# A change to a kernel

A Trainium2 kernel in Tile for eight cores. Each change is traced through the code before it is run; then its result is given, and at the end why.

## The inputs

From the reference program:

~~~python
D_MODEL = 1024
BATCH = 1
SEQ = 1024
DEPTH = 1
CHUNK = 64
N_META = 16
N_SB_HEADS = 8
SB_HEAD_DIM = 64
SB_WIDTH = N_SB_HEADS * SB_HEAD_DIM
CONV_CHANNELS = 512
CONV_KERNEL = 31
MIX_WIDTH = SB_WIDTH + CONV_CHANNELS
IN_COLS = 3 * SB_WIDTH + 2 * CONV_CHANNELS
D_FF = ((8 * D_MODEL // 3 + 255) // 256) * 256
QUERY_BLOCK = 128
EPS = 1e-6
kernel_name = "hybrid_stickbreak_conformer_conv_block"
_drawn_inputs = setup_float32
def setup_float32(seed: int = 0) -> dict:
    key = jax.random.key(0)
    ks = jax.random.split(key, 16)
    f32 = jnp.float32
    nrm = lambda k, shape, s: jax.random.normal(k, shape, f32) * s
    return {
        "x": jax.random.normal(ks[0], (BATCH, SEQ, D_MODEL), f32),
        "meta_tokens": nrm(ks[1], (N_META, D_MODEL), 1.0),
        "mix_norm_g": 1.0 + nrm(ks[2], (DEPTH, D_MODEL), 0.02),
        "w_in": nrm(ks[3], (DEPTH, D_MODEL, IN_COLS), D_MODEL ** -0.5),
        "conv_dw_w": nrm(ks[4], (DEPTH, CONV_KERNEL, CONV_CHANNELS), CONV_KERNEL ** -0.5),
        "conv_dw_b": nrm(ks[5], (DEPTH, CONV_CHANNELS), 0.02),
        "conv_ln_g": 1.0 + nrm(ks[6], (DEPTH, CONV_CHANNELS), 0.02),
        "conv_ln_b": nrm(ks[7], (DEPTH, CONV_CHANNELS), 0.02),
        "w_out": nrm(ks[8], (DEPTH, MIX_WIDTH, D_MODEL), MIX_WIDTH ** -0.5),
        "ffn_norm_g": 1.0 + nrm(ks[9], (DEPTH, D_MODEL), 0.02),
        "w_gate": nrm(ks[10], (DEPTH, D_MODEL, D_FF), D_MODEL ** -0.5),
        "w_up": nrm(ks[11], (DEPTH, D_MODEL, D_FF), D_MODEL ** -0.5),
        "w_down": nrm(ks[12], (DEPTH, D_FF, D_MODEL), D_FF ** -0.5),
        "final_norm_g": 1.0 + nrm(ks[13], (D_MODEL,), 0.02),
    }
def setup_float32(seed=0):
    import zlib
    import numpy as np
    out = dict(_drawn_inputs(seed))
    spreads = {}
    factors = {'mix_norm_g': 4.137,
     'conv_dw_b': 3.813,
     'conv_ln_g': 15.863,
     'conv_ln_b': 36.056,
     'ffn_norm_g': 4.37,
     'final_norm_g': 20.543}
    for name, (base, spread) in spreads.items():
        noise = np.random.default_rng([zlib.crc32(name.encode()), seed]).standard_normal(out[name].shape)
        drawn = base * np.exp(spread * noise) if base else spread * noise
        out[name] = __import__('jax').numpy.asarray(drawn.astype(out[name].dtype))
    for name, factor in factors.items():
        out[name] = (out[name] * factor).astype(out[name].dtype)
    return out
def setup_inputs():
    return {k: jnp.asarray(v).astype(jnp.bfloat16) for k, v in setup_float32(0).items()}
~~~

## The kernel

This version passes the check below.

~~~python
import concourse.bass as bass
import concourse.tile as tile
from concourse import mybir
from concourse.kernels.custom_comms.mesh import (
    tile_mesh_allgather_device,
    tile_mesh_alltoall_device,
)
BF = mybir.dt.bfloat16
F32 = mybir.dt.float32
AF = mybir.ActivationFunctionType
OP = mybir.AluOpType
GROUPS = [list(range(8))]
EPS = 1e-6
D = 1024
KT = 8
NT = 1040
FF = 2816
NEG = -1.0e30
def input_shard_spec():
    ax = ("core_a", "core_b", "hbm")
    return {
        "x": (None, ax, None),
        "conv_dw_w": (None, None, ax),
        "conv_dw_b": (None, ax),
    }
def kernel(tc, ins, outs):
    nc = tc.nc
    out = outs[0]
    x = ins["x"][0]
    meta = ins["meta_tokens"]
    SZ = 190 * 1024
    with tc.sbuf_pool(name="s", bufs=1) as sp:
        WG, WU, WD, WO = 0, 45056, 90112, 135168
        R2 = WO + 16384
        class Region:
            def __init__(self, base, end):
                self.at, self.end = base, end
            def size(self, shape, dt):
                n = 1
                for k in shape[1:]:
                    n *= k
                n *= 4 if dt == F32 else 2
                return -(-n // 32) * 32
            def tile(self, shape, dt, name):
                n = self.size(shape, dt)
                t = sp.tile(shape, dt, name=name, offset=self.at, bufs=1)
                self.at += n
                assert self.at <= self.end, (name, self.at)
                return t
            def ring(self, shape, dt, name, bufs):
                n = self.size(shape, dt)
                base = self.at
                self.at += n * bufs
                assert self.at <= self.end, (name, self.at)
                cnt = [0]
                def get():
                    i = cnt[0]
                    cnt[0] += 1
                    return sp.tile(shape, dt, name=f"{name}_{i}", offset=base + (i % bufs) * n)
                return get
        C = Region(R2, SZ)
        xown = C.tile([128, D], BF, "xown")
        ident = C.tile([128, 128], BF, "ident")
        ones = C.tile([128, 1], BF, "ones")
        mhalf = C.tile([128, 1], F32, "mhalf")
        scr = C.tile([128, 2], F32, "scr")
        gfb = C.tile([128, 8], BF, "gfb")
        gf = C.tile([128, 8], F32, "gf")
        lng = C.tile([128, 4], BF, "lng")
        lnb = C.tile([128, 4], BF, "lnb")
        lngf = C.tile([128, 4], F32, "lngf")
        lnbf = C.tile([128, 4], F32, "lnbf")
        gm = C.tile([128, KT], BF, "gm")
        glb = C.tile([128, D], BF, "glb")
        apk = C.tile([128, 8, 128], BF, "apk")
        cmx = C.tile([128, 4, 128], BF, "cmx")
        R3 = C.at
        B = Region(R3, SZ)
        A = Region(WD, WD + 45056)
        hmA = B.tile([128, 4, 128], BF, "hmA")
        hmB = B.tile([128, 4, 128], BF, "hmB")
        hallA = B.tile([128, 8, 4, 128], BF, "hallA")
        hallB = B.tile([128, 8, 4, 128], BF, "hallB")
        win = B.tile([128, KT, 5, 64], BF, "win")
        hmeta = B.tile([128, KT, 16], BF, "hmeta")
        sgring = B.ring([64, 512], F32, "sg", 2)
        mt = B.tile([16, D], BF, "mt")
        mxs = B.tile([16, D], BF, "mxs")
        print("proj end", B.at, SZ, flush=True)
        junk = sp.tile([128, D], BF, name="junk", offset=WD + 32000)
        xs = sp.tile([128, D], BF, name="xs", offset=WD + 34048)
        qT = A.tile([64, D], BF, "qT")
        kT = A.tile([64, NT], BF, "kT")
        vsb = A.tile([128, 9, 64], BF, "vsb")
        U = A.tile([128, 15 + NT // 2], BF, "U")
        sw = A.tile([128, 16, 2, 64], BF, "sw")
        mask = A.tile([128, 128], BF, "mask")
        i2 = A.tile([128, 64], BF, "i2")
        dw = A.tile([31, 2, 64], BF, "dw")
        w2 = A.tile([128, 32], BF, "w2")
        dwb = A.tile([128, 1], BF, "dwb")
        dwbf = A.tile([128, 1], F32, "dwbf")
        sm = A.tile([128, 8], F32, "sm")
        sm2 = A.tile([128, 8], F32, "sm2")
        st6 = A.tile([128, 6], F32, "st6")
        mv = A.tile([128, 4], F32, "mv")
        omring = A.ring([128, NT + 1], F32, "om", 2)
        wring = A.ring([128, NT], BF, "w", 2)
        wTring = A.ring([128, 9, 128], BF, "wT", 2)
        apay = A.tile([64, 8, 128], BF, "apay")
        cpay = A.tile([64, 8, 128], BF, "cpay")
        crecv = A.tile([64, 8, 128], BF, "crecv")
        cn = A.tile([128, 512], BF, "cn")
        ysg = A.tile([128, 4, 128], BF, "ysg")
        yv = A.tile([128, 4, 128], BF, "yv")
        print("att end", A.at, WD + 45056, flush=True)
        wo = sp.tile([128, KT, D], BF, name="wo", offset=WO)
        wg = sp.tile([128, KT, FF], BF, name="wg", offset=WG)
        wu = sp.tile([128, KT, FF], BF, name="wu", offset=WU)
        chunks = [(i * 512, min(512, FF - i * 512)) for i in range(6)]
        with tc.psum_pool(name="pa", bufs=2) as pp:
            def rstd(dst, tmp, src, n):
                nc.gpsimd.tensor_scalar(tmp, src, EPS, None, op0=OP.add)
                nc.gpsimd.tensor_tensor(out=dst, in0=tmp, in1=mhalf[:n], op=OP.pow)
            wos = ins["w_out"][0].rearrange("(kt p) n -> p kt n", p=128)
            wgs = ins["w_gate"][0].rearrange("(kt p) n -> p kt n", p=128)
            wus = ins["w_up"][0].rearrange("(kt p) n -> p kt n", p=128)
            wlist = []
            for kt in (4, 5, 6, 7, 0, 1, 2, 3):
                wlist.append((wo[:, kt], wos[:, kt], wo[:, kt, 0:1]))
            for (o, n) in chunks:
                for dst, src in ((wg, wgs), (wu, wus)):
                    step = 2 if n == 512 else 4
                    for k in range(0, KT, step):
                        wlist.append((dst[:, k : k + step, o : o + n], src[:, k : k + step, o : o + n], dst[:, k, o : o + 1]))
            wpos = [0]
            def weights(upto):
                for d, s, _ in wlist[wpos[0] : upto]:
                    nc.sync.dma_start(out=d, in_=s)
                wpos[0] = max(wpos[0], upto)
            def hold(src):
                g = wlist[wpos[0]][2]
                nc.vector.tensor_copy(g[0 : src.shape[0]], src)
            with tc.manual_schedule():
                nc.sync.dma_start(out=xown[:], in_=x[:, :])
                nc.scalar.dma_start(out=mt[:], in_=meta[:, :])
                nc.scalar.dma_start(out=gm[:], in_=ins["mix_norm_g"][0].rearrange("(kt p) -> p kt", p=128), allow_slow_non_contiguous=True)
                pid = nc.sync.partition_id()
                win_src = ins["w_in"][0].rearrange("(kt p) (f e) -> p kt f e", p=128, f=5)
                for f in range(5):
                    nc.sync.dma_start(out=win[:, :, f], in_=win_src[:, :, f, bass.ds(pid * 64, 64)])
                nc.vector.memset(scr[:], 0.0)
                nc.vector.memset(mhalf[:], -0.5)
                nc.vector.memset(ones[:], 1.0)
                nc.vector.memset(mask[:], 0.0)
                nc.vector.memset(w2[:], 0.0)
                nc.vector.memset(U[:, 0:15], 0.0)
                nc.scalar.activation(scr[:, 1:2], scr[:, 0:1], AF.Sigmoid)
                nc.gpsimd.memset(ident[:], 1.0)
                nc.gpsimd.affine_select(ident[:], ident[:], pattern=[[1, 128]], compare_op=OP.is_equal, fill=0.0, base=0, channel_multiplier=-1)
                for k in range(2):
                    nc.gpsimd.dma_start(out=dw[:, k], in_=ins["conv_dw_w"][0])
                dwb_src = ins["conv_dw_b"][0].rearrange("(c o) -> c o", o=1)
                nc.gpsimd.dma_start(out=dwb[0:64], in_=dwb_src, allow_slow_non_contiguous=True)
                nc.scalar.activation(junk[:], xown[:], AF.Square, scale=1.0 / 32.0, accum_out=sm[:, 0:1])
                nc.scalar.activation(junk[:16], mt[:], AF.Square, scale=1.0 / 32.0, accum_out=sm2[:16, 0:1])
                rstd(sm[:, 2:3], sm[:, 1:2], sm[:, 0:1], 128)
                hp = pp.tile([128, KT, 128], BF, name="hp", tag="tp", bufs=2)
                for half, dst in enumerate((hmA, hmB)):
                    s = slice(half * 512, half * 512 + 512)
                    nc.vector.tensor_scalar(xs[:, s], xown[:, s], sm[:, 2:3], None, op0=OP.mult)
                    for kt in range(half * 4, half * 4 + 4):
                        nc.tensor.transpose(hp[:, kt], xs[:, kt * 128 : (kt + 1) * 128], ident[:])
                for half, dst in enumerate((hmA, hmB)):
                    nc.vector.tensor_copy(dst[:], hp[:, half * 4 : half * 4 + 4])
                with tc.collective(replica_groups=GROUPS, shared_outs=[hallA[:], hallB[:]], sems=2) as cc:
                    s0, s1 = cc.sems
                    cc.remote_dma_broadcast_einops(hallA[:].rearrange("p r k t -> p r (k t)"), hmA[:].rearrange("p k t -> p (k t)"), remote_sem=s0, repeat="R p f -> S p R f")
                    cc.remote_dma_broadcast_einops(hallB[:].rearrange("p r k t -> p r (k t)"), hmB[:].rearrange("p k t -> p (k t)"), remote_sem=s1, repeat="R p f -> S p R f")
                    hold(hmB[:, 0, 0:1])
                    rstd(sm2[:16, 2:3], sm2[:16, 1:2], sm2[:16, 0:1], 16)
                    for f in range(2):
                        nc.vector.tensor_tensor(out=win[:, :, f], in0=win[:, :, f], in1=gm[:].unsqueeze(2).broadcast_to([128, KT, 64]), op=OP.mult)
                    nc.vector.tensor_scalar(mxs[:], mt[:], sm2[:16, 2:3], None, op0=OP.mult)
                    mp = pp.tile([128, KT, 16], BF, name="mp", tag="av", bufs=2)
                    for kt in range(KT):
                        nc.tensor.transpose(mp[:, kt], mxs[:, kt * 128 : (kt + 1) * 128], ident[:16, :16])
                    wt = pp.tile([128, 32], BF, name="wt", tag="av", bufs=2)
                    nc.tensor.transpose(wt[:, 0:31], dw[:].rearrange("j a c -> j (a c)"), ident[0:31, 0:31])
                    nc.vector.tensor_copy(hmeta[:], mp[:])
                    nc.vector.tensor_copy(i2[0:64], ident[0:64, 0:64])
                    nc.vector.tensor_copy(i2[64:128], ident[64:128, 64:128])
                    nc.vector.tensor_copy(w2[0:64, 1:32], wt[0:64, 0:31])
                    nc.vector.tensor_copy(w2[64:128, 0:31], wt[64:128, 0:31])
                    for f in range(2, 5):
                        nc.vector.tensor_tensor(out=win[:, :, f], in0=win[:, :, f], in1=gm[:].unsqueeze(2).broadcast_to([128, KT, 64]), op=OP.mult)
                    weights(14)
                    nc.gpsimd.affine_select(mask[:], mask[:], pattern=[[-1, 128]], compare_op=OP.is_gt, fill=NEG, base=0, channel_multiplier=1)
                    for p2 in range(2):
                        st = 1 - p2
                        w2v = w2[:].rearrange("p (d two) -> p d two", two=2)[:, :, st : st + 1]
                        nc.gpsimd.tensor_tensor(
                            out=sw[:, :, p2, :],
                            in0=i2[:].unsqueeze(1).broadcast_to([128, 16, 64]),
                            in1=w2v.broadcast_to([128, 16, 64]),
                            op=OP.mult,
                        )
                    nc.gpsimd.dma_start(out=dwb[64:128], in_=dwb_src, allow_slow_non_contiguous=True)
                    nc.gpsimd.dma_start(out=lng[:], in_=ins["conv_ln_g"][0].rearrange("(j p) -> p j", p=128), allow_slow_non_contiguous=True)
                    nc.gpsimd.dma_start(out=lnb[:], in_=ins["conv_ln_b"][0].rearrange("(j p) -> p j", p=128), allow_slow_non_contiguous=True)
                    nc.gpsimd.dma_start(out=gfb[:], in_=ins["ffn_norm_g"][0].rearrange("(kt p) -> p kt", p=128), allow_slow_non_contiguous=True)
                    nc.gpsimd.dma_start(out=glb[:], in_=ins["final_norm_g"].rearrange("(o n) -> o n", o=1).broadcast_to([128, D]))
                    cc.wait_inc(s0, 16, acquire=[hallA[:]])
                    cc.wait_inc(s1, 16, acquire=[hallB[:]])
            def hseg(kt, g):
                src = hallA if kt < 4 else hallB
                return src[:, 4 * g : 4 * g + 4, kt % 4, :]
            def htile(kt, r):
                src = hallA if kt < 4 else hallB
                return src[:, r, kt % 4, :]
            def wcol(kt, f):
                return win[:, kt, f : f + 2].rearrange("p a b -> p (a b)")
            mq = pp.tile([128, 3, 64], F32, name="mq", tag="av", bufs=2)
            for kt in range(KT):
                nc.tensor.matmul(mq[:, 0, 0:16], lhsT=wcol(kt, 0), rhs=hmeta[:, kt], start=kt == 0, stop=kt == KT - 1)
            for kt in range(KT):
                nc.tensor.matmul(mq[:16, 1, :], lhsT=hmeta[:, kt], rhs=win[:, kt, 2], start=kt == 0, stop=kt == KT - 1)
            for kt in range(KT):
                nc.tensor.matmul(mq[:, 2, 0:16], lhsT=wcol(kt, 3), rhs=hmeta[:, kt], start=kt == 0, stop=kt == KT - 1)
            nc.vector.tensor_copy(kT[:, 0:16], mq[64:128, 0, 0:16])
            nc.vector.tensor_copy(vsb[:16, 0], mq[:16, 1, :])
            def gate(src, n, s0):
                sg = sgring()
                nc.scalar.activation(sg[:, :n], src[64:128], AF.Sigmoid)
                for p in range(2):
                    nc.vector.tensor_tensor(
                        out=U[p * 64 : (p + 1) * 64, 15 + s0 : 15 + s0 + n // 2],
                        in0=src[0:64].rearrange("c (s two) -> c s two", two=2)[:, :, p],
                        in1=sg[:, :n].rearrange("c (s two) -> c s two", two=2)[:, :, p],
                        op=OP.mult,
                    )
            gate(mq[:, 2, 0:16], 16, 0)
            qk = [pp.tile([128, 512], F32, name=f"qk{g}", tag="mm", bufs=2) for g in range(2)]
            for kh in range(2):
                for g in range(2):
                    for kt in range(kh * 4, kh * 4 + 4):
                        nc.tensor.matmul(qk[g][:], lhsT=wcol(kt, 0), rhs=hseg(kt, g), start=kt == 0, stop=kt == KT - 1)
            for g in (1, 0):
                nc.vector.tensor_copy(kT[:, 16 + 512 * g : 528 + 512 * g], qk[g][64:128])
                nc.scalar.copy(qT[:, 512 * g : 512 * g + 512], qk[g][0:64])
            def project_v():
                vp = pp.tile([128, 8, 64], F32, name="vp", tag="mm", bufs=2)
                for r in range(8):
                    for kt in range(KT):
                        nc.tensor.matmul(vp[:, r], lhsT=htile(kt, r), rhs=win[:, kt, 2], start=kt == 0, stop=kt == KT - 1)
                nc.scalar.copy(vsb[:, 1:9], vp[:])
            def project_conv(g):
                cc_ = pp.tile([128, 512], F32, name="cc", tag="mm", bufs=2)
                for kt in range(KT):
                    nc.tensor.matmul(cc_[:], lhsT=wcol(kt, 3), rhs=hseg(kt, g), start=kt == 0, stop=kt == KT - 1)
                gate(cc_[:], 512, 8 + 256 * g)
            st = {}
            def scores(i):
                W = 144 + 128 * i
                nch = -(-W // 512)
                om = omring()
                st[i] = om
                cb = [W * c // nch for c in range(nch + 1)]
                nc.vector.memset(om[:, W : W + 1], 1.0)
                for c in reversed(range(nch)):
                    a, b = cb[c], cb[c + 1]
                    z = pp.tile([128, 512], F32, name="z", tag="z", bufs=2)
                    last = c == nch - 1
                    nc.tensor.matmul(z[:, : b - a], lhsT=qT[:, 128 * i : 128 + 128 * i], rhs=kT[:, a:b], start=True, stop=not last)
                    if last:
                        nc.tensor.matmul(z[:, b - a - 128 : b - a], lhsT=ident[:], rhs=mask[:], start=False, stop=True)
                    nc.scalar.activation(om[:, a:b], z[:, : b - a], AF.Sigmoid, scale=-0.125)
            def sticks(i):
                W = 144 + 128 * i
                om = st[i]
                omr = om[:, 0:W][:, ::-1]
                nc.vector.tensor_tensor_scan(out=omr, data0=omr, data1=omr, initial=1.0, op0=OP.mult, op1=OP.bypass)
                w = wring()
                st[i] = w
                nc.vector.tensor_tensor(out=w[:, :W], in0=om[:, 1 : W + 1], in1=om[:, 0:W], op=OP.subtract)
            def values(i):
                w = st[i]
                tp = pp.tile([128, KT, 128], BF, name="tpw", tag="tp", bufs=2)
                for j in range(i + 1):
                    nc.tensor.transpose(tp[:, j], w[:, 16 + 128 * j : 144 + 128 * j], ident[:])
                wT = wTring()
                nc.scalar.copy(wT[:, 0 : i + 1], tp[:, 0 : i + 1])
                tm = pp.tile([16, 128], BF, name="tm", tag="av", bufs=2)
                nc.tensor.transpose(tm[:], w[:, 0:16], ident[:])
                nc.vector.tensor_copy(wT[:16, 8], tm[:])
                av = pp.tile([64, 128], F32, name="av", tag="av", bufs=2)
                for j in range(i + 1):
                    nc.tensor.matmul(av[:], lhsT=vsb[:, j + 1], rhs=wT[:, j], start=j == 0, stop=False)
                nc.tensor.matmul(av[:], lhsT=vsb[:16, 0], rhs=wT[:16, 8], start=False, stop=True)
                nc.scalar.copy(apay[:, i], av[:])
            def conv():
                nc.vector.tensor_copy(dwbf[:], dwb[:])
                cv = pp.tile([128, 512], F32, name="cv", tag="mm", bufs=2)
                for d in range(16):
                    nc.tensor.matmul(cv[:], lhsT=sw[:, d].rearrange("p a b -> p (a b)"), rhs=U[:, d + 8 : d + 8 + 512], start=d == 0, stop=d == 15)
                for p in range(2):
                    nc.scalar.activation(
                        cpay[:].rearrange("c r (s two) -> c (r s) two", two=2)[:, :, p],
                        cv[p * 64 : (p + 1) * 64],
                        AF.Identity,
                        bias=dwbf[p * 64 : (p + 1) * 64],
                    )
                hold(cpay[:, 0, 1:2])
                weights(27)
                tile_mesh_alltoall_device(tc, crecv[:], cpay[:], replica_groups=GROUPS)
            def conv_norm():
                ct = pp.tile([128, 512], BF, name="ct", tag="mm", bufs=2)
                for c in range(8):
                    nc.tensor.transpose(ct[:, c * 64 : (c + 1) * 64], crecv[:, c], ident[0:64, 0:64])
                nc.vector.bn_stats(st6[:], ct[:])
                nc.vector.bn_aggr(mv[:, 0:2], st6[:])
                rstd(mv[:, 3:4], mv[:, 2:3], mv[:, 1:2], 128)
                nc.vector.tensor_scalar(cn[:], ct[:], mv[:, 0:1], mv[:, 3:4], op0=OP.subtract, op1=OP.mult)
            def conv_silu():
                ctb = pp.tile([128, 4, 128], BF, name="ctb", tag="mm", bufs=2)
                for j in range(4):
                    nc.tensor.transpose(ctb[:, j], cn[:, j * 128 : (j + 1) * 128], ident[:])
                for j in range(4):
                    nc.scalar.activation(ysg[:, j], ctb[:, j], AF.Sigmoid, scale=lngf[:, j : j + 1], bias=lnbf[:, j : j + 1])
                    nc.vector.tensor_scalar(yv[:, j], ctb[:, j], lngf[:, j : j + 1], lnbf[:, j : j + 1], op0=OP.mult, op1=OP.add)
                nc.vector.tensor_tensor(out=cmx[:], in0=yv[:], in1=ysg[:], op=OP.mult)
            ET = mybir.EngineType
            region = tc.manual_schedule(engines={ET.SP, ET.Pool, ET.Activation})
            region.__enter__()
            scores(7)
            sticks(7)
            project_v()
            scores(6)
            project_conv(0)
            sticks(6)
            values(7)
            scores(5)
            project_conv(1)
            sticks(5)
            values(6)
            scores(4)
            sticks(4)
            conv()
            nc.vector.tensor_copy(lngf[:], lng[:])
            nc.vector.tensor_copy(lnbf[:], lnb[:])
            nc.vector.tensor_copy(gf[:], gfb[:])
            values(5)
            scores(3)
            sticks(3)
            values(4)
            scores(2)
            sticks(2)
            values(3)
            conv_norm()
            scores(1)
            sticks(1)
            values(2)
            conv_silu()
            scores(0)
            sticks(0)
            values(1)
            values(0)
            nc.scalar.activation(scr[:, 1:2], scr[:, 0:1], AF.Silu)
            hold(apay[:, 0, 0:1])
            tile_mesh_alltoall_device(tc, apk[0:64], apay[:], replica_groups=GROUPS)
            ho = [pp.tile([128, 4, 128], F32, name=f"ho{i}", tag="mm", bufs=2) for i in range(2)]
            for m in range(8):
                hm = ho[m // 4][:, m % 4]
                cs = slice(m * 128, (m + 1) * 128)
                nc.tensor.matmul(hm, lhsT=xown[:, cs], rhs=ident[:], start=m % 4 == 0, stop=False)
                for j in range(4):
                    nc.tensor.matmul(hm, lhsT=wo[:, 4 + j, cs], rhs=cmx[:, j], start=False, stop=False)
            nc.vector.tensor_copy(
                apk[64:128].rearrange("p (j two) t -> p j two t", two=2)[:, :, 0],
                apk[0:64].rearrange("p (j two) t -> p j two t", two=2)[:, :, 1],
            )
            weights(len(wlist))
            F = Region(R3, SZ)
            hT = F.tile([128, 8, 128], BF, "hT")
            hTr = F.tile([128, 8, 128], BF, "hTr")
            sq = F.tile([128, 8, 128], BF, "sq")
            aT = F.tile([128, 22, 128], BF, "aT")
            o_ = F.tile([128, D], BF, "o")
            junk2 = F.tile([128, 512], BF, "junk2")
            ms = F.tile([128, 4], F32, "ms")
            ms3 = F.tile([128, 6], F32, "ms3")
            slr = F.ring([128, 512], F32, "sl", 2)
            ar = F.ring([128, 512], BF, "a", 2)
            for m in range(8):
                hm = ho[m // 4][:, m % 4]
                for j in range(4):
                    nc.tensor.matmul(hm, lhsT=wo[:, j, m * 128 : (m + 1) * 128], rhs=apk[:, 2 * j], start=False, stop=j == 3 and m % 4 == 3)
                if m % 4 == 3:
                    for q in range(m - 3, m + 1):
                        nc.vector.tensor_scalar(hT[:, q], ho[m // 4][:, q % 4], gf[:, q : q + 1], None, op0=OP.mult)
                    nc.scalar.activation(sq[:, m - 3 : m + 1], ho[m // 4][:], AF.Square, scale=1.0 / 32.0)
                    nc.scalar.copy(hTr[:, m - 3 : m + 1], ho[m // 4][:])
            region.__exit__(None, None, None)
        with tc.psum_pool(name="pb", bufs=2, reuse_waits="tile") as pp:
            wd = sp.tile([128, 22, D], BF, name="wd", offset=WD)
            wds = ins["w_down"][0].rearrange("(f p) n -> p f n", p=128)
            for i in range(2):
                s = slice(i * 512, (i + 1) * 512)
                for f in range(0, 22, 2):
                    nc.sync.dma_start(out=wd[:, f : f + 2, s], in_=wds[:, f : f + 2, s])
            ss = pp.tile([128, 1], F32, name="ss", tag="acc", bufs=2)
            def up(ci):
                o, n = chunks[ci]
                g = pp.tile([128, 512], F32, name="g", tag="g", bufs=2)
                u = pp.tile([128, 512], F32, name="u", tag="u", bufs=2)
                for kt in range(KT):
                    nc.tensor.matmul(g[:, :n], lhsT=hT[:, kt], rhs=wg[:, kt, o : o + n], start=kt == 0, stop=kt == KT - 1)
                if ci == 0:
                    for m in range(8):
                        nc.tensor.matmul(ss[:], lhsT=sq[:, m], rhs=ones[:], start=m == 0, stop=m == 7)
                    nc.vector.tensor_scalar(ms[:, 2:3], ss[:], EPS, None, op0=OP.add)
                    nc.gpsimd.tensor_tensor(out=ms[:, 3:4], in0=ms[:, 2:3], in1=mhalf[:], op=OP.pow)
                for kt in range(KT):
                    nc.tensor.matmul(u[:, :n], lhsT=hT[:, kt], rhs=wu[:, kt, o : o + n], start=kt == 0, stop=kt == KT - 1)
                sl, a = slr(), ar()
                nc.scalar.activation(sl[:, :n], g[:, :n], AF.Silu, scale=ms[:, 3:4])
                nc.vector.scalar_tensor_tensor(a[:, :n], in0=u[:, :n], scalar=ms[:, 3:4], in1=sl[:, :n], op0=OP.mult, op1=OP.mult)
                return a
            def flip(ci, a):
                n = chunks[ci][1]
                tp = pp.tile([128, 4, 128], BF, name="tpa", tag="tp", bufs=2)
                nf = n // 128
                for j in range(nf):
                    nc.tensor.transpose(tp[:, j], a[:, j * 128 : (j + 1) * 128], ident[:])
                nc.vector.tensor_copy(aT[:, ci * 4 : ci * 4 + nf], tp[:, :nf])
            prev = None
            for ci in range(6):
                a = up(ci)
                if prev is not None:
                    flip(ci - 1, prev)
                prev = a
            dn = [pp.tile([128, 512], F32, name=f"dn{i}", tag="acc", bufs=2) for i in range(2)]
            for i in range(2):
                for m in range(4):
                    nc.tensor.matmul(dn[i][:, m * 128 : (m + 1) * 128], lhsT=hTr[:, i * 4 + m], rhs=ident[:], start=m == 0, stop=False)
                for f in range(22):
                    if i == 0 and f == 20:
                        flip(5, prev)
                    nc.tensor.matmul(dn[i][:], lhsT=aT[:, f], rhs=wd[:, f, i * 512 : (i + 1) * 512], start=False, stop=f == 21)
                nc.scalar.activation(junk2[:], dn[i][:], AF.Square, scale=1.0 / 32.0, accum_out=ms3[:, i : i + 1])
            nc.vector.scalar_tensor_tensor(ms3[:, 2:3], in0=ms3[:, 0:1], scalar=EPS, in1=ms3[:, 1:2], op0=OP.add, op1=OP.add)
            nc.gpsimd.tensor_tensor(out=ms3[:, 3:4], in0=ms3[:, 2:3], in1=mhalf[:], op=OP.pow)
            for i in range(2):
                s = slice(i * 512, (i + 1) * 512)
                nc.vector.scalar_tensor_tensor(o_[:, s], in0=dn[i][:], scalar=ms3[:, 3:4], in1=glb[:, s], op0=OP.mult, op1=OP.mult)
            every = sp.tile([128, 8, D], BF, name="every", offset=WO)
            tile_mesh_allgather_device(tc, every[:], o_[:], "R p f -> S p R f", replica_groups=GROUPS)
            nc.sync.dma_start(out=out[0].rearrange("(r p) f -> p r f", p=128), in_=every[:])
~~~

## The check

Each version is built for the chip and then run in the instruction-level simulator with its race detector on. The run must end, and the outputs must be finite and agree with the reference within bounds. A version can fail by a data race, a semaphore race, a deadlock, NaN or inf, wrong values, a read of memory that it has not written, or a refusal by the build. The simulator fills memory that was never written with NaN and refuses most reads of bytes that still belong to an earlier tile. Tile gives a tile its slot at its first write; tiles of one tag take their slots in the order in which the code first writes them, while other ready work may be reordered; a deadlock over slots is found when the kernel is built. The race detector takes semaphore waits and drains, with what follows from them, as order. Queue order serves between TensorE's matmuls and transposes, except in the row-tile case below; on another engine it does not order a compute instruction's write after an earlier compute instruction's read, whatever the distance. It also counts as data races, when nothing orders them, two engines on one PSUM bank and 32-partition quadrant, reads included; two matmuls from different row tiles of one tiling mode into one bank and quadrant; and two Pool instructions in which different Q7 cores both read or both write the same 16 partitions, the cores being counted from each operand's start partition. A wait on an engine's compute instruction covers its earlier compute instructions. Most reads of SBUF or PSUM bytes last written under another tensor's name are refused, padding included.

## Change 1, to the kernel above

~~~diff
--- before.py
+++ after.py
@@ -1,10 +1,9 @@
 import concourse.bass as bass
 import concourse.tile as tile
 from concourse import mybir
-from concourse.kernels.custom_comms.mesh import (
-    tile_mesh_allgather_device,
-    tile_mesh_alltoall_device,
-)
+from concourse.kernels.custom_comms.mesh import tile_mesh_alltoall_device
+from concourse.libnrt import PhysicalAddress, get_dma_mask_from_physical
+from concourse.replica_groups import logical_to_physical_core_id
 BF = mybir.dt.bfloat16
 F32 = mybir.dt.float32
 AF = mybir.ActivationFunctionType
@@ -104,7 +103,7 @@
         sm2 = A.tile([128, 8], F32, "sm2")
         st6 = A.tile([128, 6], F32, "st6")
         mv = A.tile([128, 4], F32, "mv")
-        omring = A.ring([128, NT + 1], F32, "om", 2)
+        omring = A.ring([128, NT + 1], F32, "om", 3)
         wring = A.ring([128, NT], BF, "w", 2)
         wTring = A.ring([128, 9, 128], BF, "wT", 2)
         apay = A.tile([64, 8, 128], BF, "apay")
@@ -138,9 +137,9 @@
                 for d, s, _ in wlist[wpos[0] : upto]:
                     nc.sync.dma_start(out=d, in_=s)
                 wpos[0] = max(wpos[0], upto)
-            def hold(src):
+            def hold(src, copy):
                 g = wlist[wpos[0]][2]
-                nc.vector.tensor_copy(g[0 : src.shape[0]], src)
+                copy(g[0 : src.shape[0]], src)
             with tc.manual_schedule():
                 nc.sync.dma_start(out=xown[:], in_=x[:, :])
                 nc.scalar.dma_start(out=mt[:], in_=meta[:, :])
@@ -177,7 +176,10 @@
                     s0, s1 = cc.sems
                     cc.remote_dma_broadcast_einops(hallA[:].rearrange("p r k t -> p r (k t)"), hmA[:].rearrange("p k t -> p (k t)"), remote_sem=s0, repeat="R p f -> S p R f")
                     cc.remote_dma_broadcast_einops(hallB[:].rearrange("p r k t -> p r (k t)"), hmB[:].rearrange("p k t -> p (k t)"), remote_sem=s1, repeat="R p f -> S p R f")
-                    hold(hmB[:, 0, 0:1])
+                    hold(hmB[:, 0, 0:1], nc.vector.tensor_copy)
+                    warm = pp.tile([128, 512], F32, name="warm", tag="z", bufs=2)
+                    for _ in range(9):
+                        nc.tensor.matmul(warm[:], lhsT=ident[:], rhs=hmA[:].rearrange("p k t -> p (k t)"), start=True, stop=True)
                     rstd(sm2[:16, 2:3], sm2[:16, 1:2], sm2[:16, 0:1], 16)
                     for f in range(2):
                         nc.vector.tensor_tensor(out=win[:, :, f], in0=win[:, :, f], in1=gm[:].unsqueeze(2).broadcast_to([128, KT, 64]), op=OP.mult)
@@ -194,7 +196,7 @@
                     nc.vector.tensor_copy(w2[64:128, 0:31], wt[64:128, 0:31])
                     for f in range(2, 5):
                         nc.vector.tensor_tensor(out=win[:, :, f], in0=win[:, :, f], in1=gm[:].unsqueeze(2).broadcast_to([128, KT, 64]), op=OP.mult)
-                    weights(14)
+                    weights(18)
                     nc.gpsimd.affine_select(mask[:], mask[:], pattern=[[-1, 128]], compare_op=OP.is_gt, fill=NEG, base=0, channel_multiplier=1)
                     for p2 in range(2):
                         st = 1 - p2
@@ -210,6 +212,10 @@
                     nc.gpsimd.dma_start(out=lnb[:], in_=ins["conv_ln_b"][0].rearrange("(j p) -> p j", p=128), allow_slow_non_contiguous=True)
                     nc.gpsimd.dma_start(out=gfb[:], in_=ins["ffn_norm_g"][0].rearrange("(kt p) -> p kt", p=128), allow_slow_non_contiguous=True)
                     nc.gpsimd.dma_start(out=glb[:], in_=ins["final_norm_g"].rearrange("(o n) -> o n", o=1).broadcast_to([128, D]))
+                    nc.gpsimd.tensor_copy(dwbf[:], dwb[:])
+                    nc.gpsimd.tensor_copy(lngf[:], lng[:])
+                    nc.gpsimd.tensor_copy(lnbf[:], lnb[:])
+                    nc.gpsimd.tensor_copy(gf[:], gfb[:])
                     cc.wait_inc(s0, 16, acquire=[hallA[:]])
                     cc.wait_inc(s1, 16, acquire=[hallB[:]])
             def hseg(kt, g):
@@ -220,6 +226,8 @@
                 return src[:, r, kt % 4, :]
             def wcol(kt, f):
                 return win[:, kt, f : f + 2].rearrange("p a b -> p (a b)")
+            region = tc.manual_schedule()
+            region.__enter__()
             mq = pp.tile([128, 3, 64], F32, name="mq", tag="av", bufs=2)
             for kt in range(KT):
                 nc.tensor.matmul(mq[:, 0, 0:16], lhsT=wcol(kt, 0), rhs=hmeta[:, kt], start=kt == 0, stop=kt == KT - 1)
@@ -232,33 +240,35 @@
             def gate(src, n, s0):
                 sg = sgring()
                 nc.scalar.activation(sg[:, :n], src[64:128], AF.Sigmoid)
-                for p in range(2):
-                    nc.vector.tensor_tensor(
-                        out=U[p * 64 : (p + 1) * 64, 15 + s0 : 15 + s0 + n // 2],
-                        in0=src[0:64].rearrange("c (s two) -> c s two", two=2)[:, :, p],
-                        in1=sg[:, :n].rearrange("c (s two) -> c s two", two=2)[:, :, p],
-                        op=OP.mult,
-                    )
-            gate(mq[:, 2, 0:16], 16, 0)
+                def mul():
+                    for p in range(2):
+                        nc.vector.tensor_tensor(
+                            out=U[p * 64 : (p + 1) * 64, 15 + s0 : 15 + s0 + n // 2],
+                            in0=src[0:64].rearrange("c (s two) -> c s two", two=2)[:, :, p],
+                            in1=sg[:, :n].rearrange("c (s two) -> c s two", two=2)[:, :, p],
+                            op=OP.mult,
+                        )
+                return mul
+            gate(mq[:, 2, 0:16], 16, 0)()
             qk = [pp.tile([128, 512], F32, name=f"qk{g}", tag="mm", bufs=2) for g in range(2)]
             for kh in range(2):
-                for g in range(2):
+                for g in (0, 1) if kh == 0 else (1, 0):
                     for kt in range(kh * 4, kh * 4 + 4):
                         nc.tensor.matmul(qk[g][:], lhsT=wcol(kt, 0), rhs=hseg(kt, g), start=kt == 0, stop=kt == KT - 1)
-            for g in (1, 0):
-                nc.vector.tensor_copy(kT[:, 16 + 512 * g : 528 + 512 * g], qk[g][64:128])
-                nc.scalar.copy(qT[:, 512 * g : 512 * g + 512], qk[g][0:64])
-            def project_v():
-                vp = pp.tile([128, 8, 64], F32, name="vp", tag="mm", bufs=2)
-                for r in range(8):
+            nc.vector.tensor_copy(kT[:, 528:1040], qk[1][64:128])
+            nc.scalar.copy(qT[:, 512:1024], qk[1][0:64])
+            nc.scalar.copy(kT[:, 16:528], qk[0][64:128])
+            nc.vector.tensor_copy(qT[:, 0:512], qk[0][0:64])
+            vp = pp.tile([128, 8, 64], F32, name="vp", tag="z", bufs=2)
+            def project_v(lo, hi):
+                for r in range(lo, hi):
                     for kt in range(KT):
                         nc.tensor.matmul(vp[:, r], lhsT=htile(kt, r), rhs=win[:, kt, 2], start=kt == 0, stop=kt == KT - 1)
-                nc.scalar.copy(vsb[:, 1:9], vp[:])
             def project_conv(g):
                 cc_ = pp.tile([128, 512], F32, name="cc", tag="mm", bufs=2)
                 for kt in range(KT):
                     nc.tensor.matmul(cc_[:], lhsT=wcol(kt, 3), rhs=hseg(kt, g), start=kt == 0, stop=kt == KT - 1)
-                gate(cc_[:], 512, 8 + 256 * g)
+                return gate(cc_[:], 512, 8 + 256 * g)
             st = {}
             def scores(i):
                 W = 144 + 128 * i
@@ -283,26 +293,28 @@
                 w = wring()
                 st[i] = w
                 nc.vector.tensor_tensor(out=w[:, :W], in0=om[:, 1 : W + 1], in1=om[:, 0:W], op=OP.subtract)
-            def values(i):
+            def flip(i):
                 w = st[i]
                 tp = pp.tile([128, KT, 128], BF, name="tpw", tag="tp", bufs=2)
                 for j in range(i + 1):
                     nc.tensor.transpose(tp[:, j], w[:, 16 + 128 * j : 144 + 128 * j], ident[:])
-                wT = wTring()
-                nc.scalar.copy(wT[:, 0 : i + 1], tp[:, 0 : i + 1])
                 tm = pp.tile([16, 128], BF, name="tm", tag="av", bufs=2)
                 nc.tensor.transpose(tm[:], w[:, 0:16], ident[:])
-                nc.vector.tensor_copy(wT[:16, 8], tm[:])
+                wT = wTring()
+                st[i] = wT
+                nc.scalar.copy(wT[:, 0 : i + 1], tp[:, 0 : i + 1])
+                nc.scalar.copy(wT[:16, 8], tm[:])
+            def values(i):
+                wT = st[i]
                 av = pp.tile([64, 128], F32, name="av", tag="av", bufs=2)
                 for j in range(i + 1):
                     nc.tensor.matmul(av[:], lhsT=vsb[:, j + 1], rhs=wT[:, j], start=j == 0, stop=False)
                 nc.tensor.matmul(av[:], lhsT=vsb[:16, 0], rhs=wT[:16, 8], start=False, stop=True)
                 nc.scalar.copy(apay[:, i], av[:])
-            def conv():
-                nc.vector.tensor_copy(dwbf[:], dwb[:])
-                cv = pp.tile([128, 512], F32, name="cv", tag="mm", bufs=2)
-                for d in range(16):
+            def conv(cv, lo, hi):
+                for d in range(lo, hi):
                     nc.tensor.matmul(cv[:], lhsT=sw[:, d].rearrange("p a b -> p (a b)"), rhs=U[:, d + 8 : d + 8 + 512], start=d == 0, stop=d == 15)
+            def conv_send(cv):
                 for p in range(2):
                     nc.scalar.activation(
                         cpay[:].rearrange("c r (s two) -> c (r s) two", two=2)[:, :, p],
@@ -310,11 +322,11 @@
                         AF.Identity,
                         bias=dwbf[p * 64 : (p + 1) * 64],
                     )
-                hold(cpay[:, 0, 1:2])
-                weights(27)
+                hold(cpay[:, 0, 1:2], nc.scalar.copy)
+                weights(26)
                 tile_mesh_alltoall_device(tc, crecv[:], cpay[:], replica_groups=GROUPS)
             def conv_norm():
-                ct = pp.tile([128, 512], BF, name="ct", tag="mm", bufs=2)
+                ct = pp.tile([128, 512], BF, name="ct", tag="z", bufs=2)
                 for c in range(8):
                     nc.tensor.transpose(ct[:, c * 64 : (c + 1) * 64], crecv[:, c], ident[0:64, 0:64])
                 nc.vector.bn_stats(st6[:], ct[:])
@@ -322,52 +334,62 @@
                 rstd(mv[:, 3:4], mv[:, 2:3], mv[:, 1:2], 128)
                 nc.vector.tensor_scalar(cn[:], ct[:], mv[:, 0:1], mv[:, 3:4], op0=OP.subtract, op1=OP.mult)
             def conv_silu():
-                ctb = pp.tile([128, 4, 128], BF, name="ctb", tag="mm", bufs=2)
+                ctb = pp.tile([128, 4, 128], BF, name="ctb", tag="z", bufs=2)
                 for j in range(4):
                     nc.tensor.transpose(ctb[:, j], cn[:, j * 128 : (j + 1) * 128], ident[:])
                 for j in range(4):
                     nc.scalar.activation(ysg[:, j], ctb[:, j], AF.Sigmoid, scale=lngf[:, j : j + 1], bias=lnbf[:, j : j + 1])
                     nc.vector.tensor_scalar(yv[:, j], ctb[:, j], lngf[:, j : j + 1], lnbf[:, j : j + 1], op0=OP.mult, op1=OP.add)
                 nc.vector.tensor_tensor(out=cmx[:], in0=yv[:], in1=ysg[:], op=OP.mult)
-            ET = mybir.EngineType
-            region = tc.manual_schedule(engines={ET.SP, ET.Pool, ET.Activation})
-            region.__enter__()
+            project_v(4, 8)
             scores(7)
             sticks(7)
-            project_v()
+            project_v(0, 4)
+            nc.scalar.copy(vsb[:, 1:9], vp[:])
             scores(6)
-            project_conv(0)
             sticks(6)
+            mul = project_conv(0)
+            mul()
+            flip(7)
+            scores(5)
+            sticks(5)
+            mul = project_conv(1)
             values(7)
-            scores(5)
-            project_conv(1)
-            sticks(5)
-            values(6)
+            mul()
+            flip(6)
             scores(4)
             sticks(4)
-            conv()
-            nc.vector.tensor_copy(lngf[:], lng[:])
-            nc.vector.tensor_copy(lnbf[:], lnb[:])
-            nc.vector.tensor_copy(gf[:], gfb[:])
-            values(5)
+            cv = pp.tile([128, 512], F32, name="cv", tag="mm", bufs=2)
+            conv(cv, 0, 6)
+            values(6)
+            flip(5)
             scores(3)
             sticks(3)
-            values(4)
+            conv(cv, 6, 12)
+            values(5)
+            flip(4)
             scores(2)
             sticks(2)
-            values(3)
-            conv_norm()
+            conv(cv, 12, 16)
+            conv_send(cv)
+            values(4)
+            flip(3)
             scores(1)
             sticks(1)
-            values(2)
-            conv_silu()
+            values(3)
+            flip(2)
             scores(0)
             sticks(0)
+            values(2)
+            flip(1)
             values(1)
+            flip(0)
             values(0)
-            nc.scalar.activation(scr[:, 1:2], scr[:, 0:1], AF.Silu)
-            hold(apay[:, 0, 0:1])
+            hold(apay[:, 0, 0:1], nc.scalar.copy)
             tile_mesh_alltoall_device(tc, apk[0:64], apay[:], replica_groups=GROUPS)
+            conv_norm()
+            conv_silu()
+            nc.scalar.activation(scr[:, 1:2], ysg[:, 3, 0:1], AF.Silu)
             ho = [pp.tile([128, 4, 128], F32, name=f"ho{i}", tag="mm", bufs=2) for i in range(2)]
             for m in range(8):
                 hm = ho[m // 4][:, m % 4]
@@ -400,7 +422,6 @@
                         nc.vector.tensor_scalar(hT[:, q], ho[m // 4][:, q % 4], gf[:, q : q + 1], None, op0=OP.mult)
                     nc.scalar.activation(sq[:, m - 3 : m + 1], ho[m // 4][:], AF.Square, scale=1.0 / 32.0)
                     nc.scalar.copy(hTr[:, m - 3 : m + 1], ho[m // 4][:])
-            region.__exit__(None, None, None)
         with tc.psum_pool(name="pb", bufs=2, reuse_waits="tile") as pp:
             wd = sp.tile([128, 22, D], BF, name="wd", offset=WD)
             wds = ins["w_down"][0].rearrange("(f p) n -> p f n", p=128)
@@ -453,6 +474,30 @@
             for i in range(2):
                 s = slice(i * 512, (i + 1) * 512)
                 nc.vector.scalar_tensor_tensor(o_[:, s], in0=dn[i][:], scalar=ms3[:, 3:4], in1=glb[:, s], op0=OP.mult, op1=OP.mult)
-            every = sp.tile([128, 8, D], BF, name="every", offset=WO)
-            tile_mesh_allgather_device(tc, every[:], o_[:], "R p f -> S p R f", replica_groups=GROUPS)
-            nc.sync.dma_start(out=out[0].rearrange("(r p) f -> p r f", p=128), in_=every[:])
+            region.__exit__(None, None, None)
+            every = sp.tile([128, 7, D], BF, name="every", offset=WO)
+            with tc.collective(replica_groups=GROUPS, shared_outs=[every[:]], sems=1) as cc:
+                (got,) = cc.sems
+                for arm in tc.SwitchCoreId([mybir.EngineType.Pool], n=128):
+                    rank = arm.logical % 8
+                    first = arm.logical - rank
+                    to = logical_to_physical_core_id(first, arm.node_id_4)
+                    if rank:
+                        pa = PhysicalAddress.from_phys(to, node_id=arm.node_id_4)
+                        cc.remote_dma(
+                            every[:, rank - 1],
+                            o_[:],
+                            remote_sem=got,
+                            pid=pa.pnc,
+                            routing_id=pa.rid,
+                            dma_engine_mask=get_dma_mask_from_physical(int(arm) % 128, to),
+                        )
+                    else:
+                        n = 0
+                        for r in range(1, 8):
+                            src = logical_to_physical_core_id(first + r, arm.node_id_4)
+                            n += bin(get_dma_mask_from_physical(src, to)).count("1")
+                        cc.wait_entry_barrier(synchronizes=[every[:]])
+                        cc.wait_inc(got, n, acquire=[every[:]])
+            nc.sync.dma_start(out=out[0, 0:128], in_=o_[:])
+            nc.sync.dma_start(out=out[0, 128:1024].rearrange("(r p) f -> p r f", p=128), in_=every[:])
~~~

### Trace

1. The diff in order:
   - Imports: the allgather goes; physical-address helpers come in.
   - `omring`: 3 slots instead of 2, which shifts later tiles of region A.
   - `hold(src, copy)`: the caller picks the engine.
   - `warm`: nine matmuls on PSUM tag `z`.
   - `weights(18)`, later `weights(26)`.
   - Four casts (`dwbf`, `lngf`, `lnbf`, `gf`) move to Pool.
   - `manual_schedule()` covers all engines, from `mq` to `o_`.
   - `gate` returns `mul`; the two copies of `qk[0]` swap engines.
   - `vp`, `ct`, `ctb` move to tag `z`; `vp` is filled in halves.
   - `flip`/`values` are split; `conv` goes in thirds; the order changes.
   - The tail: `every` is [128,7,D], filled by `remote_dma` to rank 0, with two output DMAs.

2. Space in A, in bytes. `qT` through `sw`: 2048+2080+1152+1088+4096 = 10464. `mask`, `i2`, `dw`, `w2`: 704, giving 11168. Six 32-byte tiles: 11360. `om` 3×4192: 23936. `w` 2×2080: 28096. `wT` 2×2304: 32704. Three payloads of 2048: 38848. `cn`, `ysg`, `yv`: 41920, under 45056. `junk` (32000 to 34048) and `xs` (to 36096) now lie under `wT` slot 1, `apay` and `cpay`. Their last accesses are the squares and the hp transposes, long before the first `wT` write, and Tile tracks the overlap. It fits.

3. `warm` reads `ident` and `hmA`, both written before under those names. It has K=128, N=512 fp32, one bank, and each matmul starts afresh. No read of it exists, so NaN cannot spread. The remote DMA also only reads `hmA`.

4. Can `vp` on `z` block the scores? `project_v(4, 8)` gives `vp` one slot. `scores(7)` has W=1040, nch=3, bounds 0, 346, 693, 1040: three `z` tiles while `vp` stays open until the copy after `project_v(0, 4)`. Slots come from a free pool, so the three `z` tiles can reuse warm's slot in turn, each after its Sigmoid. Those Sigmoids need only `z`, so the build has an order. The two halves of `vp` hold complete accumulation groups on separate columns; a later `start` clears bits, not data. No cycle.

5. Other tags in program order. `mm`: qk0, qk1, cc0, cc1, cv, ho0, ho1; cc1's `mul` precedes cv, and cv ends at `conv_send`. `tp` and `av` tiles each end within their own flip or values. `ct` and `ctb` come after the last score. In `pb`, `acc` is ss, dn0, dn1, and ss is read in chunk 0. Program order serves every slot.

6. SBUF rings by hand. `w7` slot 0, `w6` slot 1, `w5` slot 0: `flip(7)` precedes `sticks(5)`. Middle: `w3` in slot 0 follows `flip(5)`. Last: `w0` in slot 1 follows `flip(2)`. `wT7` is consumed by `values(7)` before `flip(5)` reuses slot 0. `a` slot 0 is rewritten in `up(2)` after `flip(0)`. `st[i]` successively holds om, w, wT, each read at its own stage. These close.

7. Does a split conv lose its sum? `cv` starts at d=0 and stops at d=15; the matmuls between go to other banks. The Trainium skill limits the `first_mm` clearing to the output's bank, so `cv` keeps its bits. The last U slice is 23:535 and U has 535 columns. Both `mul` calls come before d=0.

8. Evacuation and casts. ACT writes `kT[:, 16:528]`, DVE the rest of `kT`: all 1040 columns before `scores(7)`. ACT may read PSUM. The Pool casts touch SBUF only, after DMAs that filled all 128 partitions, including `dwb[64:128]`. The second hold gates entry 18, the third entry 26; both copies write 64 partitions of `wg`, whose DMA comes later. The Silu preload reads `ysg[:, 3]`, already written.

9. `conv_norm` follows the second all-to-all. Pool's rstd may queue behind that collective's wait, but `apay` does not need `conv_norm`, so each core can send first. No circular wait.

10. The tail's semaphore. Ranks 1 to 7 send `o_` into `every[:, rank - 1]`. Rank 0 sums the engine-mask popcounts and does `cc.wait_inc(got, n, acquire=[every[:]])`. `got` belongs to this collective only, and slots 0 to 6 match output rows 128 to 1023. On rank 0 all 7 slots are filled before the output read. How `remote_dma` awaits the entry barrier on senders is not printed.

11. Who writes `every` on ranks 1 to 7? The destination is always `to = logical_to_physical_core_id(first, ...)`, the group's rank 0. The branch `if rank:` has no local write and no wait. Yet the last line lies outside the switch: `nc.sync.dma_start(out=out[0, 128:1024].rearrange(...), in_=every[:])`. So rank 3, for example, reads 7×1024 bf16 per partition that no core wrote there as `every`. The tile lies at WO, 14336 bytes over `wo`'s 16384: those bytes were last written by the `w_out` DMAs under the name `wo`. The removed allgather filled all 8 slots on every core, so this exposure is new.

12. The same ranks put their own `o_` into `out[0, 0:128]`, where rank 0's rows belong. If only rank 0's output is compared, that harms nothing; the printed lines do not say which core's output counts. The read in step 11 does not depend on that, as most reads of bytes last written under another tensor's name are refused.

13. Weighing: schedule, slots and sums close. The remaining fault sits on every schedule, on seven cores: a read of `every` over stale `wo` bytes. Wrong rows in those cores' outputs would come after it. Doubt stays over how the collective marks `shared_outs` on cores that receive nothing. The forecast is a refused read of another tile's data.

Verdict before the run: it reads memory that it has not written, or goes out of bounds (chance of passing: 39 in 100).

### Result

The version read memory that it had not written, or went out of bounds.

~~~text
concourse.bass_interp.WorkerFailure: Worker process crashed during simulation: 3 (exit code 1), 6 (exit code 1)
Worker 3 raised RuntimeError: Attempt to read data for sbuf tensor every_1102 (id: 103) accessed memory that's potentially conflicting with
- wo_143 (line 116, id: 52)
(The other workers' errors are in this exception's `raised`, and on stderr.)
~~~

## Why change 1 failed

Another version passed the same check. Against the failing version:

~~~diff
--- before.py
+++ after.py
@@ -500,4 +500,5 @@
                         cc.wait_entry_barrier(synchronizes=[every[:]])
                         cc.wait_inc(got, n, acquire=[every[:]])
             nc.sync.dma_start(out=out[0, 0:128], in_=o_[:])
-            nc.sync.dma_start(out=out[0, 128:1024].rearrange("(r p) f -> p r f", p=128), in_=every[:])
+            with tc.If(pid == 0):
+                nc.sync.dma_start(out=out[0, 128:1024].rearrange("(r p) f -> p r f", p=128), in_=every[:])
~~~

In the tail every sender targets one core: `to = logical_to_physical_core_id(first, arm.node_id_4)`, and `if rank:` pushes `o_` into `every[:, rank - 1]` there. Ranks 1 to 7 write nothing to their own `every` and announce no count for it. Yet the closing `nc.sync.dma_start(... in_=every[:])` stands after the switch, so all eight cores issue it.

`every` sits at `offset=WO`, where `wo` was filled by the `w_out` DMAs: 7 × 1024 × 2 = 14336 bytes inside wo's 16384. On worker 3 those bytes are still `wo_143`, the tensor the message names against `every_1102`. The check's rule on bytes last written under another tensor's name refuses the read. The old allgather gave every core all eight slots.

The repair puts that DMA under `with tc.If(pid == 0):`, so the cores that receive nothing no longer read `every`. That cures the read. Those cores still write their own `o_` to `out[0, 0:128]`, so only the core with `pid == 0` holds the full result, and the passing run shows the check accepts this.

On a chip (not run) the DMA would copy stale weight bytes into rows 128 to 1023 of those cores' outputs. Whether anyone uses them is not printed, so real harm is unclear.

The trace in hindsight. The forecast was right, and step 11 decided it: no local write of `every` on ranks 1 to 7, an unconditional read after the switch, stale `wo` beneath. Recounted: A ends at 41920 bytes, `every` at 14336, U at 535 columns; all hold. No step that bears on the result is false; step 5 is too broad where it says that `tp` and `av` tiles each end within their own flip or values, since `hp`, `mp`, `wt` and `mq` share those tags and end earlier, in the setup copies and the first gate. Step 10 left a guess open, how `remote_dma` awaits the entry barrier on senders. Step 12's doubt is settled by the passing version, which keeps that write on every core. Step 13's doubt over `shared_outs` is settled: it does not mark the buffer as written on cores that receive nothing.

To carry over. When an allgather is replaced by a gather to one rank, check every later read of the gathered tile: on a rank that receives nothing, an unguarded read meets whatever tile held those bytes before.
